# A change to a kernel

A Trainium2 kernel in raw Bass. Each change is traced through the code before it is run; then its result is given, and at the end why.

## The inputs

From the reference program:

~~~python
D_MODEL = 2048
BATCH = 1
SEQ = 512
DEPTH = 2
N_MIXERS = 4
MIX_WIDTH = D_MODEL
GROUP_WIDTH = MIX_WIDTH // N_MIXERS
HEAD_DIM = 128
N_HEADS = GROUP_WIDTH // HEAD_DIM
GLA_DK = HEAD_DIM // 2
GLA_DV = HEAD_DIM
GLA_RANK = 16
GLA_GATE_NORM = 16.0
GLA_CHUNK = 64
SWA_KV_HEADS = N_HEADS // 2
SWA_WINDOW = 128
DIFF_DQK = HEAD_DIM // 2
DIFF_BLOCK = 128
GDN_CONV = 4
GDN_CHUNK = 64
NORM_EPS = 1e-6
PROJ_SIZES = (
    N_HEADS * GLA_DK, N_HEADS * GLA_DK, N_HEADS * GLA_DV, GLA_RANK, GROUP_WIDTH,
    N_HEADS * HEAD_DIM, SWA_KV_HEADS * HEAD_DIM, SWA_KV_HEADS * HEAD_DIM, GROUP_WIDTH,
    N_HEADS * 2 * DIFF_DQK, N_HEADS * 2 * DIFF_DQK, N_HEADS * HEAD_DIM, GROUP_WIDTH,
    3 * GROUP_WIDTH, N_HEADS, N_HEADS, GROUP_WIDTH,
)
PROJ_WIDTH = 7192
kernel_name = "hybrid_parallel_heads_gla_swa_diff_gdn"
_drawn_inputs = setup_inputs
def setup_inputs(seed: int = 0) -> dict:
    key = jax.random.key(seed)
    ks = jax.random.split(key, 20)
    f32 = jnp.float32
    nrm = lambda k, shape: jax.random.normal(k, shape, f32)
    dt = jnp.exp(jax.random.uniform(ks[17], (DEPTH, N_HEADS), f32) * (math.log(0.1) - math.log(0.001)) + math.log(0.001))
    return {
        'x': nrm(ks[0], (BATCH, SEQ, D_MODEL)),
        'norm_g': 1.0 + 0.02 * nrm(ks[1], (DEPTH, D_MODEL)),
        'w_in': nrm(ks[2], (DEPTH, D_MODEL, PROJ_WIDTH)) * D_MODEL ** -0.5,
        'w_out': nrm(ks[3], (DEPTH, MIX_WIDTH, D_MODEL)) * MIX_WIDTH ** -0.5,
        'gla_w_lr2': nrm(ks[4], (DEPTH, GLA_RANK, N_HEADS * GLA_DK)) * GLA_RANK ** -0.5,
        'gla_b_lr2': 0.1 * nrm(ks[5], (DEPTH, N_HEADS * GLA_DK)),
        'gla_norm_g': 1.0 + 0.02 * nrm(ks[6], (DEPTH, GLA_DV)),
        'swa_q_norm_g': 1.0 + 0.02 * nrm(ks[7], (DEPTH, HEAD_DIM)),
        'swa_k_norm_g': 1.0 + 0.02 * nrm(ks[8], (DEPTH, HEAD_DIM)),
        'swa_sinks': nrm(ks[9], (DEPTH, N_HEADS)),
        'diff_q_norm_g': 1.0 + 0.02 * nrm(ks[10], (DEPTH, DIFF_DQK)),
        'diff_k_norm_g': 1.0 + 0.02 * nrm(ks[11], (DEPTH, DIFF_DQK)),
        'diff_lambda': 0.1 * nrm(ks[12], (DEPTH, 4, DIFF_DQK)),
        'diff_subln_g': 1.0 + 0.02 * nrm(ks[13], (DEPTH, HEAD_DIM)),
        'gdn_conv_w': nrm(ks[14], (DEPTH, GDN_CONV, 3 * GROUP_WIDTH)) * GDN_CONV ** -0.5,
        'gdn_A_log': jnp.log(jax.random.uniform(ks[15], (DEPTH, N_HEADS), f32, 1.0, 16.0)),
        'gdn_dt_bias': dt + jnp.log(-jnp.expm1(-dt)),
        'gdn_norm_g': 1.0 + 0.02 * nrm(ks[16], (DEPTH, HEAD_DIM)),
    }
def setup_inputs(seed=0):
    import zlib
    import numpy as np
    out = dict(_drawn_inputs(seed))
    spreads = {}
    factors = {'gla_b_lr2': 3.2,
     'gla_norm_g': 6.782,
     'swa_q_norm_g': 8.0,
     'swa_k_norm_g': 8.0,
     'diff_q_norm_g': 8.0,
     'diff_k_norm_g': 8.0,
     'diff_lambda': 4.35,
     'diff_subln_g': 8.0,
     'gdn_norm_g': 7.168,
     'swa_sinks': 64.0}
    for name, (base, spread) in spreads.items():
        noise = np.random.default_rng([zlib.crc32(name.encode()), seed]).standard_normal(out[name].shape)
        drawn = base * np.exp(spread * noise) if base else spread * noise
        out[name] = __import__('jax').numpy.asarray(drawn.astype(out[name].dtype))
    for name, factor in factors.items():
        out[name] = (out[name] * factor).astype(out[name].dtype)
    return out
~~~

## The kernel

This version passes the check below. Parts that the changes do not touch are left out, as marked.

~~~python
import math
from contextlib import ExitStack
import concourse.bass as bass
import numpy as np
from concourse import mybir
F32 = mybir.dt.float32
F32R = mybir.dt.float32r
U8 = mybir.dt.uint8
ALU = mybir.AluOpType
ACT = mybir.ActivationFunctionType
AX = mybir.AxisListType
P = 128
# ... lines 13 to 16 left out
HEADS, HD, DK = 4, 128, 64
CH = 64
# ... lines 19 to 23 left out
OFF = dict(aq=0, av=512, alr=1024, az=1040, bq=1552, bkv=2064, bz=2576, cq=3088, ck=3600, cv=4112, cz=4624,
           dq=5136, dk=5648, dv=6160, dbeta=6672, da=6676, dz=6680)
# ... lines 26 to 38 left out
SLOT = dict(dq=4, dk=5, dv=8, dz=3, bz=4, az=5, aq=6, av=7, bq=11, bkv=9, cq=3, ck=11, cv=12, cz=5)
# ... lines 40 to 43 left out
CONV = dict(dq=10, dk=11, dv=12)
# ... lines 45 to 52 left out
BLK = 32
GAP = 9
class Steps:
    def __init__(self, sem, steps, before=0):
        self.sem, self.steps, self.before = sem, steps, before
# ... lines 58 to 72 left out
    return [fmt + x for x in out] if fmt else out
T = range(TILES)
H = range(HEADS)
SUBST = range(BLK - 2, 0, -1)
TWOS = range(TILES // 2)
def gdn_pe():
    out = []
# ... lines 80 to 86 stand in the diff
def gdn_act():
    out = []
    for u in TWOS:
        a, b = 2 * u, 2 * u + 1
        out += [f"{t}.{x}" for t in (a, b) for x in "sqk ex lnk rk irk".split()]
# ... lines 92 to 98 stand in the diff
    out = ["0.kn", "1.kn"] + [f"{t}.dx{h}" for t in (0, 1) for h in H]
    for u in TWOS:
        a, b = 2 * u, 2 * u + 1
        out += [f"{a}.{x}" for x in "red ke nb ei".split()]
# ... lines 103 to 114 stand in the diff
        out += [f"{b}.{x}" for x in "rn0 rn1 rn2 rn qs".split()] + [f"{a}.redo", f"{a}.mo"] + ([f"{a+2}.kn"] if u + 1 < len(TWOS) else []) + [f"{b}.w"]
        out += [f"{a}.{x}" for x in y] + ([f"{b}.s{x}" for x in ("0", "1", "2", "")] if b < TILES - 1 else [])
        out += [f"{b}.o"] + ([f"{b+2}.dx{h}" for h in H] + [f"{b+2}.kn"] if u + 1 < len(TWOS) else [])
    return out + [f"{TILES-1}.{x}" for x in ["redo", "mo"] + y]
QUADS = range(P // BLK)
def gla_pe():
    out = []
# ... lines 122 to 124 left out
def gla_act():
    out = []
    for t in T:
        out += [f"{t}.{x}" for x in "abs e l eb enb gate".split()]
        out += [f"{m}.{x}" for m in ([t - 1] if t else []) + ([t] if t == TILES - 1 else []) for x in "sqo0 sqo1 lno ro".split()]
    return out
def gla_dve():
    out = []
    for t in T:
        out += [f"{t}.{x}" for x in "g gh gl qd ki".split() + [f"qk{r}{c}" for r in QUADS for c in QUADS]]
        out += [f"{t}.d{j}{c}" for j in range(2) for c in QUADS] + [f"{t}.at0", f"{t}.at1"]
        out += ([f"{t-1}.redo"] + [f"{t-1}.y{h}" for h in H] if t else [])
        out += [f"{t}.{x}" for x in ("u0 s00 s01 u1 s10 s11" if t < TILES - 1 else "u0 s00 s01").split()]
        out += [f"{t}.g3"]
    return out + [f"{TILES-1}.{x}" for x in "redo y0 y1 y2 y3".split()]
def swa_pe():
    out = []
    for t in T:
        out += ([f"{t-1}.pv"] if t else []) + [f"{t}.{x}" for x in "s0 s1 pt0 pt1".split()]
    return out + [f"{TILES-1}.pv"]
def swa_act():
    return [f"{t}.{x}" for t in T for x in ("gate p0 p1 p2 p3 es" if t else "gate p0 p1 p2 p3 es PT0").split()]
def swa_dve():
    out = []
    for t in T:
        out += [f"{t}.{x}" for x in ("b0 b1 b2 b3" if t == 0 else "b0 b1 b2 b3 cm").split()]
        out += [f"{t}.{x}" for x in "mx mxs nm es g3 den rd".split()]
        out += [f"{t}.{x}" for x in ("PT1 y0 y1 y2 y3" if t == 0 else "PTp PTo y0 y1 y2 y3").split()]
    return out
TURNED = "k0 k1".split()
NORM_ACT = "ck lnc rc".split()
NORM_DVE = "redc ck".split()
SWA_NORM_ACT = names("sq", T) + ["lnq", "rq", "sk", "lnk", "rk"] + names("gq", H) + names("sc", T) + ["lnc", "rc"]
# ... lines 158 to 191 left out
def hybrid_trunk(nc, x, wstream, wsmall, pcol, prow, wlr, cf, masks, out, rows, hops):
    ctx = ExitStack()
    with ctx:
# ... lines 195 to 198 left out
        slots = sb("slots", [P, SLOTS, TILES, GW])
# ... lines 200 to 232 left out
        def unit(n, k):
            return slot(n)[:, k].rearrange("p (h c) -> p h c", h=HEADS)
        gen = [general[:, i].rearrange("p (h c) -> p h c", h=HEADS) for i in range(2)]
        ident = cf_sb[:, 0:128]
        upto, after, upto_all, after_all = (cf_sb[:, 128 * i:128 * i + 128] for i in range(1, 5))
# ... lines 238 to 251 left out
        banks = ctx.enter_context(nc.psum_tensor("mix", [P, 4, GW], F32))
        mix = [banks[:, i] for i in range(4)]
        mh = [m.rearrange("p (h c) -> p h c", h=HEADS) for m in mix]
        U = dict(S=unit(8, 0), W=unit(8, 1), R=(unit(8, 3), unit(7, 3)), QS=(unit(8, 2), gen[1]),
                 KE=(unit(9, 0), unit(9, 1)), QK=(unit(9, 2), unit(9, 3)), NT=(unit(7, 0), unit(7, 1)),
                 EX=(unit(6, 0), unit(6, 1)), EI=(unit(6, 2), unit(6, 3)), TT=(unit(13, 0), unit(13, 1)))
        U["QN"] = U["EI"] + (gen[1], unit(9, 1))
        U["SQ"] = slot(13)[:, 2:4].rearrange("p a (h c) -> p (a h) c", h=HEADS)
        two_tt = slot(13)[:, 0:2].rearrange("p a (h c) -> p (a h) c", h=HEADS)
# ... lines 261 to 275 stand in the diff
                   redo=general[:, 0, 64 * i + 28:64 * i + 32], mo=general[:, 0, 64 * i + 32:64 * i + 36])
              for i in range(2)]
        s12 = slot(12).rearrange("p a b -> p (a b)")
        s13 = slot(13).rearrange("p a b -> p (a b)")
        V = dict(T0=s12[:, 128:384], G=s12[:, 384:640], EB=s12[:, 640:896],
                 ENB=s13[:, 512:768], EBT=s12[:, 0:128].rearrange("p (j q c) -> p j q c", j=2, q=2),
                 QD=s13[:, 0:256], KI=s13[:, 256:512],
                 GH=halves[:, 0:256], GL=halves[:, 256:512], UPTO=halves[:, 512:640],
                 QKT=(s12[:, 1536:2048], s12[:, 1024:1536]), GATE=unit(13, 3), SQO=gen[1], AT=gen[0],
# ... lines 285 to 287 left out
        W = dict(QT=slot(QT_SLOT), KT=s6[:, 0:1024].rearrange("p (g n) -> p g n", g=2), GATE=unit(6, 3),
# ... lines 289 to 294 left out
        Z = dict(S=((f10[0], f10[1]), (f10[2], f10[3])), WT=(unit(4, 0), unit(4, 1)), OS=unit(4, 2), SQO=unit(4, 3),
# ... lines 296 to 298 left out
                 GATE=unit(13, 0))
# ... lines 300 to 356 left out
        CONV_DVE = Steps(sem("conv_dve"), [x for c in ("dq", "dk", "dv") for b in range(5)
                                           for x in ([f"{c}{b}{s}" for s in ("t2", "t1", "t0")] if b < 4 else []) +
                                           ([f"{c}{b-1}mul"] if b else [])])
        CONV_ACT = Steps(sem("conv_act"), [x for c in ("dq", "dk", "dv")
                                           for x in [f"{c}{b}t3" for b in range(4)] + [f"{c}{b}" for b in range(4)]])
        D_PE = Steps(sem("gdn_pe"), gdn_pe())
        D_ACT = Steps(sem("gdn_act"), gdn_act())
        D_DVE = Steps(sem("gdn_dve"), gdn_dve())
# ... lines 365 to 460 left out
        def _(pe):
# ... lines 462 to 482 left out
            def project(l, q, kt0, kts, act_kt, turned=False, ahead=None, mixer=None, stages=1, skip=0,
                        spread=1.0, last_of=True):
                slots_n, given = int(spread * 2 * (kts - skip)), 0
                for k in range(kts):
# ... lines 487 to 494 left out
                    for b in range(4):
                        if k == 0:
                            pe.wait_ge(acc_free, acc_free_value(l, q, b))
                        c = slice(b * P, b * P + P)
# ... lines 499 to 515 left out
                assert not mixer or given == stages
                if mixer and last_of:
                    for _ in mixer:
                        pass
            def gdn(l):
                q, k, v = (slot(CONV[c]) for c in ("dq", "dk", "dv"))
                def quarters():
                    for x in range(2):
# ... lines 524 to 530 stand in the diff
                    last.then_inc(D_PE.sem, D_PE.one(step))
                def dve_at(step):
                    pe.wait_ge(D_DVE.sem, D_DVE.at(l, step))
                def act_at(step):
                    pe.wait_ge(D_ACT.sem, D_ACT.at(l, step))
                def products(t, bank, lhsT, rhs, step):
                    for h in H:
                        last = nc.tensor.matmul(mh[bank][:, h], lhsT[:, h], rhs[:, h], start=True, stop=True)
                    done(f"{t}.{step}", last)
                for u in TWOS:
                    a, b = 2 * u, 2 * u + 1
                    ka, qa, kb, qb = (s[:, :, t * P:t * P + P] for t in (a, b) for s in (k, q))
                    if u:
                        dve_at(f"{a-1}.o")
# ... lines 545 to 551 left out
                    products(a, 0, ka, qa, "kq")
                    products(b, 1, kb, qb, "kq")
                    yield
                    for _ in range(GAP):
                        yield
                    dve_at(f"u{u}.in{P // BLK - 1}")
                    plain()
                    for x, n, h, js, j, rs_, r, ns in quarters():
# ... lines 560 to 571 stand in the diff
                                                start=True, stop=True)
                    done(f"u{u}.q", last)
# ... lines 574 to 603 stand in the diff
                    dve_at(f"{a}.w")
                    products(a, 1, U["KE"][0], U["W"], "s")
                    products(a, 0, U["QK"][0], U["W"], "o")
                    yield
                    dve_at(f"{a}.s")
                    products(b, 2, kb, U["S"], "ks")
                    products(b, 3, qb, U["S"], "qs")
                    yield
                    dve_at(f"{a}.o")
                    dve_at(f"{b}.rn")
                    products(b, 0, U["TT"][1], U["R"][1], "tr")
                    yield
                    dve_at(f"{b}.w")
# ... lines 617 to 620 left out
            def gla(l, t):
# ... lines 622 to 624 left out
                else:
                    pe.wait_ge(D_DVE.sem, D_DVE.at(l, f"{TILES-1}.y3"))
                pe.wait_ge(wlr_in, l * 16 + 16)
                nc.tensor.matmul(mix[1][:, 0:256], smT[:, t * P:t * P + P], wlr_sb[:, :],
# ... lines 629 to 631 left out
                for part in ("GH", "GL"):
                    last = nc.tensor.matmul(mix[0][:, 0:256], V["UPTO"], V[part],
# ... lines 634 to 637 left out
                def from_state(t):
                    pe.wait_ge(A_DVE.sem, A_DVE.at(l, f"{t}.s11" if t < TILES - 1 else f"{t}.s01"))
                    for h in H:
                        b, p = slice(DK * (h % 2), DK * (h % 2) + DK), h // 2
                        for j in range(2):
                            r = slice(CH * j, CH * j + CH)
                            last = nc.tensor.matmul(mh[3 - h % 2][r, h ^ 1], V["QKT"][t % 2][b, P * p + CH * j:P * p + CH * j + CH],
# ... lines 645 to 668 left out
                if t:
                    pe.wait_ge(A_DVE.sem, A_DVE.at(l, f"{t-1}.y3"))
# ... lines 671 to 676 left out
            def swa(l, t):
# ... lines 678 to 693 left out
                else:
                    yield
                    pe.wait_ge(A_DVE.sem, A_DVE.at(l, f"{TILES-1}.y3"))
# ... lines 697 to 700 left out
                else:
                    pe.wait_ge(B_DVE.sem, B_DVE.at(l, f"{t-1}.y3"))
# ... lines 703 to 712 left out
                for i in range(2):
# ... lines 714 to 716 left out
                    last.then_inc(B_PE.sem, B_PE.one(f"{t}.pt{i}"))
# ... lines 718 to 721 left out
            def dif(l, t):
# ... lines 723 to 726 left out
                def long_scores(g):
# ... lines 728 to 731 left out
                    else:
                        pe.wait_ge(B_DVE.sem, B_DVE.at(l, f"{TILES-1}.y3"))
# ... lines 734 to 761 left out
                        last = nc.tensor.transpose(mh[2][:, h], Z["S"][h // 2][0][:, 256 * (h % 2):256 * (h % 2) + P],
                                                   ident)
# ... lines 764 to 810 left out
            def turn_y(l):
                pe.wait_ge(C_DVE.sem, C_DVE.at(l, "0.y3"))
# ... lines 813 to 869 left out
        def _(act):
# ... lines 871 to 913 left out
            def w_hi_first(g):
# ... lines 915 to 918 left out
                for k in range(2):
                    if g == 0:
                        act.wait_ge((first_raw_in, raw_in[0])[k], 16)
                    nc.scalar.activation(w_hi[:, g % HI, k], w_raw[:, g % RAW, k], ACT.Copy).then_inc(hi_made, 1)
# ... lines 923 to 937 left out
            for l in range(DEPTH):
# ... lines 939 to 982 left out
                nc.scalar.activation(decs[:, :, :, :].rearrange("p a t h -> p (a t h)"), mix[3][:, 0:48], ACT.Exp) \
# ... lines 984 to 986 left out
                conv_gate("dv")
# ... lines 988 to 990 left out
                def out_scale(t):
                    mo = gs[t % 2]["mo"]
                    act.wait_ge(D_DVE.sem, D_DVE.at(l, f"{t}.mo"))
                    nc.scalar.activation(mo, mo, ACT.Ln).then_inc(D_ACT.sem, D_ACT.one(f"{t}.lno"))
                    act.wait_ge(D_ACT.sem, D_ACT.at(l, f"{t}.lno"))
                    nc.scalar.activation(mo, mo, ACT.Exp, scale=-0.5).then_inc(D_ACT.sem, D_ACT.one(f"{t}.ro"))
                def gdn():
                    w = lambda st, step: act.wait_ge(st.sem, st.at(l, step))
                    s = lambda step: (D_ACT.sem, D_ACT.one(step))
                    def natural(t):
                        G = gs[t % 2]
                        w(D_DVE, f"{t}.kn")
                        nc.scalar.activation(U["SQ"][:, 4:8], U["KE"][t % 2], ACT.Square).then_inc(*s(f"{t}.sqk"))
                        w(D_DVE, f"{t}.dx3")
                        nc.scalar.activation(U["EX"][t % 2], U["EX"][t % 2], ACT.Exp).then_inc(*s(f"{t}.ex"))
                        w(D_DVE, f"{t}.red")
                        nc.scalar.activation(G["lnk"], G["ss"][:, 4:8], ACT.Ln, bias=eps_t[:, :]) \
                            .then_inc(*s(f"{t}.lnk"))
                        w(D_ACT, f"{t}.lnk")
                        nc.scalar.activation(G["rk"], G["lnk"], ACT.Exp, scale=-1.0).then_inc(*s(f"{t}.rk"))
                        nc.scalar.activation(G["irk"], G["lnk"], ACT.Exp, scale=0.5).then_inc(*s(f"{t}.irk"))
                    def q_squares(t):
                        w(D_DVE, f"{t}.qn")
                        nc.scalar.activation(U["QN"][t], U["QN"][t], ACT.Square).then_inc(*s(f"{t}.sqq"))
                    for u in TWOS:
                        a, b = 2 * u, 2 * u + 1
                        natural(a)
                        yield
                        natural(b)
                        yield
                        for t in (a, b):
                            x = t % 2
                            w(D_DVE, f"{t}.nt3")
# ... lines 1024 to 1031 stand in the diff
                        yield
                        for i in range(GAP):
                            yield
                            if u == 0 and i < TILES:
                                if i == 0:
# ... lines 1037 to 1053 stand in the diff
                        w(D_DVE, f"{a}.o")
                        nc.scalar.activation(U["W"], U["QS"][0], ACT.Square).then_inc(*s(f"{a}.sqo"))
                        yield
                        yield
                        out_scale(a)
                        yield
                        w(D_DVE, f"{b}.o")
                        nc.scalar.activation(U["W"], U["QS"][1], ACT.Square).then_inc(*s(f"{b}.sqo"))
                        yield
                delta = gdn()
                for c, n in GDN_STAGES.items():
                    for _ in range(n - 1):
                        next(delta)
                    if c == "bz":
                        act.wait_ge(D_DVE.sem, D_DVE.at(l, f"{TILES-1}.g3"))
                    if c == "aq":
                        act.wait_ge(D_DVE.sem, D_DVE.at(l, f"{TILES-1}.qk"))
# ... lines 1071 to 1084 left out
                for t in T:
# ... lines 1086 to 1088 left out
                    nc.scalar.activation(V["T0"], mix[1][:, 0:256], ACT.Abs).then_inc(*s("abs"))
# ... lines 1090 to 1094 left out
                    nc.scalar.activation(V["EB"], mix[0][:, 0:256], ACT.Exp, scale=1.0 / 16).then_inc(*s("eb"))
                    nc.scalar.activation(V["ENB"], mix[0][:, 0:256], ACT.Exp, scale=-1.0 / 16).then_inc(*s("enb"))
# ... lines 1097 to 1100 left out
                    for m in ([t - 1] if t else []) + ([t] if t == TILES - 1 else []):
# ... lines 1102 to 1105 left out
                        for i in range(2):
                            nc.scalar.activation(V["SQO"][:, i::2], mh[3 - i][:, 1 - i::2], ACT.Square) \
                                .then_inc(A_ACT.sem, A_ACT.one(f"{m}.sqo{i}"))
                        act.wait_ge(A_DVE.sem, A_DVE.at(l, f"{m}.redo"))
                        nc.scalar.activation(sa, ss[:, 0:4], ACT.Ln, bias=eps_t[:, :], scale=1.0 / HD) \
                            .then_inc(A_ACT.sem, A_ACT.one(f"{m}.lno"))
                        act.wait_ge(A_ACT.sem, A_ACT.at(l, f"{m}.lno"))
                        nc.scalar.activation(sa, sa, ACT.Exp, scale=-0.5).then_inc(A_ACT.sem, A_ACT.one(f"{m}.ro"))
# ... lines 1114 to 1168 left out
                def hop_back(t):
                    act.wait_ge(hop_out, 32 * (TILES * l + t + 1))
                    for i, c in enumerate(("cq", "ck")):
                        for r in range(P // BLK):
                            to = (ws[:, :], slot(SLOT[c])[:, t])[i]
# ... lines 1174 to 1182 left out
                act.wait_ge(A_DVE.sem, A_DVE.at(l, f"{TILES-1}.y3"))
# ... lines 1184 to 1224 left out
                act.wait_ge(B_DVE.sem, B_DVE.at(l, f"{TILES-1}.y3"))
# ... lines 1226 to 1236 left out
                def dif_scale(t):
                    act.wait_ge(C_DVE.sem, C_DVE.at(l, f"{t}.redo"))
                    nc.scalar.activation(stat[:, 44:48], ss[:, 0:4], ACT.Ln, bias=eps_t[:, :], scale=1.0 / HD) \
                        .then_inc(C_ACT.sem, C_ACT.one(f"{t}.lno"))
                    act.wait_ge(C_ACT.sem, C_ACT.at(l, f"{t}.lno"))
                    nc.scalar.activation(stat[:, 44:48], stat[:, 44:48], ACT.Exp, scale=-0.5) \
                        .then_inc(C_ACT.sem, C_ACT.one(f"{t}.ro"))
                for t in back:
# ... lines 1245 to 1269 left out
                    if t == 0:
                        w(C_PE, "t")
                        nc.scalar.activation(Z["WTS"][:, 0:HEADS], mh[2], ACT.Copy).then_inc(*s("wT"))
# ... lines 1273 to 1281 left out
                    nc.scalar.activation(Z["SQO"], Z["OS"], ACT.Square).then_inc(*s("sqo"))
# ... lines 1283 to 1300 left out
        def _(dve):
# ... lines 1302 to 1356 left out
            def gate(St, l, t, Zs, tmp):
                dve.wait_ge({id(D_DVE): D_ACT, id(A_DVE): A_ACT, id(B_DVE): B_ACT, id(C_DVE): C_ACT}[id(St)].sem,
# ... lines 1359 to 1379 left out
            for l in range(DEPTH):
# ... lines 1381 to 1397 left out
                dve.tensor_tensor(smT[0:SMALL_ROWS, :], mix[0][0:SMALL_ROWS, :], rrow[0:SMALL_ROWS, :], ALU.mult).then_inc(*si("smT"))
# ... lines 1399 to 1424 left out
                def decayed(t):
                    for h in H:
                        dve.tensor_scalar(U["EX"][t % 2][:, h], unit(5, t)[:, h], glog[:, t, h:h + 1], 0.0,
                                          ALU.subtract, ALU.min).then_inc(D_DVE.sem, D_DVE.one(f"{t}.dx{h}"))
# ... lines 1429 to 1439 left out
                gw = lambda st, step: dve.wait_ge(st.sem, st.at(l, step))
                gi = lambda step: (D_DVE.sem, D_DVE.one(step))
                def turned_tile(c, t, dst, step):
                    src = slot(CONV[c])[:, :, t * P:t * P + P].rearrange("p h (r c) -> p h r c", c=BLK)
                    for r in range(P // BLK):
                        for f in range(P // BLK):
                            rs_, fs = slice(BLK * r, BLK * r + BLK), slice(BLK * f, BLK * f + BLK)
                            last = dve.transpose(dst[rs_, :, fs], src[fs, :, r])
                    last.then_inc(*gi(f"{t}.{step}"))
# ... lines 1449 to 1487 left out
                dve.memset(two_tt, 0.0).then_inc(*si("zero_tt"))
# ... lines 1489 to 1491 left out
                def gdn_mean(t):
                    G = gs[t % 2]
                    gw(D_ACT, f"{t}.sqo")
                    dve.reduce_sum(G["redo"], U["W"], AX.X).then_inc(*gi(f"{t}.redo"))
                    gw(D_DVE, f"{t}.redo")
                    dve.scalar_tensor_tensor(G["mo"], G["redo"], 1.0 / HD, G["cq"], ALU.mult, ALU.add) \
                        .then_inc(*gi(f"{t}.mo"))
                def gdn_out(t):
# ... lines 1500 to 1502 left out
                    for h in H:
                        dve.scalar_tensor_tensor(gz[:, h], U["QS"][t % 2][:, h], gs[t % 2]["mo"][:, h:h + 1], gz[:, h],
                                                 ALU.mult, ALU.mult).then_inc(*gi(f"{t}.y{h}"))
                def sums_of(t):
                    G, x = gs[t % 2], t % 2
                    gw(D_ACT, f"{t}.sqk")
                    dve.reduce_sum(G["ss"][:, 4:8], U["SQ"][:, 4:8], AX.X).then_inc(*gi(f"{t}.red"))
                    if t < TILES - 1:
                        gw(S_ACT, "decs")
                        dve.tensor_tensor(U["KE"][x], U["KE"][x], cols(decs[:, 1, t]), ALU.mult) \
                            .then_inc(*gi(f"{t}.ke"))
                def q_sums(t):
                    G = gs[t % 2]
                    gw(D_ACT, f"{t}.sqq")
                    dve.reduce_sum(G["ss"][:, 0:4], U["QN"][t], AX.X).then_inc(*gi(f"{t}.redq"))
                    gw(D_DVE, f"{t}.redq")
                    dve.tensor_scalar(G["cq"], G["ss"][:, 0:4], EPS, EPS * HD, ALU.add, ALU.mult) \
                        .then_inc(*gi(f"{t}.cq"))
                def gates_of(t):
                    G, x = gs[t % 2], t % 2
                    gw(D_ACT, f"{t}.irk")
                    dve.tensor_tensor(G["nb"], nbeta[:, t], G["rk"], ALU.mult).then_inc(*gi(f"{t}.nb"))
                    dve.tensor_tensor(U["EI"][x], U["EX"][x], heads(upto_all), ALU.mult).then_inc(*gi(f"{t}.ei"))
                def gram(t):
# ... lines 1527 to 1529 left out
                    for h in H:
                        dve.scalar_tensor_tensor(U["NT"][x][:, h], mh[2 + x][:, h], G["nb"][:, h:h + 1],
                                                 U["EX"][x][:, h], ALU.mult, ALU.mult).then_inc(*gi(f"{t}.nt{h}"))
                def masked(t):
                    gw(D_PE, f"{t}.kq")
                    gw(D_DVE, f"{t}.ei")
                    dve.tensor_tensor(U["QK"][t % 2], mh[t % 2], U["EI"][t % 2], ALU.mult).then_inc(*gi(f"{t}.qk"))
                def values_of(t):
                    R = U["R"][t % 2]
                    gw(D_DVE, f"{t}.vn")
                    dve.scalar_tensor_tensor(R, R, 1.0 if t else -1.0, cols(gs[t % 2]["irk"]),
                                             ALU.mult, ALU.mult).then_inc(*gi(f"{t}.r"))
                def old_state(t):
                    R = U["R"][t % 2]
                    gw(D_PE, f"{t}.ks")
                    gw(D_DVE, f"{t}.r")
                    for h in H:
                        dve.scalar_tensor_tensor(R[:, h], mh[2][:, h], decs[:, 0, t, h:h + 1], R[:, h],
                                                 ALU.mult, ALU.subtract).then_inc(*gi(f"{t}.{('rn0', 'rn1', 'rn2', 'rn')[h]}"))
                    gw(D_PE, f"{t}.qs")
                    dve.tensor_tensor(U["QS"][t % 2], mh[3], cols(decs[:, 0, t]), ALU.mult).then_inc(*gi(f"{t}.qs"))
                def new_values(t):
                    gw(D_PE, f"{t}.tr")
                    dve.tensor_tensor(U["W"], mh[0], cols(gs[t % 2]["nb"]), ALU.mult).then_inc(*gi(f"{t}.w"))
                def new_state(t):
                    gw(D_PE, f"{t}.s")
                    if t:
                        for h in H:
                            dve.scalar_tensor_tensor(U["S"][:, h], U["S"][:, h], decs[:, 2, t, h:h + 1], mh[1][:, h],
                                                     ALU.mult, ALU.add).then_inc(*gi(f"{t}.{('s0', 's1', 's2', 's')[h]}"))
                    else:
                        dve.tensor_copy(U["S"], mh[1]).then_inc(*gi(f"{t}.s"))
                def outputs(t):
                    gw(D_PE, f"{t}.o")
                    if t:
                        gw(D_DVE, f"{t}.qs")
                        dve.tensor_tensor(U["QS"][t % 2], mh[0], U["QS"][t % 2], ALU.add).then_inc(*gi(f"{t}.o"))
                    else:
                        dve.tensor_copy(U["QS"][0], mh[0]).then_inc(*gi(f"{t}.o"))
                def block_inverse(u):
                    gw(D_ACT, f"{2*u+1}.cut{P // BLK - 1}")
                    dve.tensor_tensor(N_blk, N_blk, after_blk.unsqueeze(1).broadcast_to([P, 8, BLK]), ALU.mult) \
                        .then_inc(*gi(f"u{u}.up"))
                    gw(D_DVE, f"u{u}.up")
                    dve.tensor_tensor(Y_blk, N_blk, diag_blk.unsqueeze(1).broadcast_to([P, 8, BLK]), ALU.add) \
                        .then_inc(*gi(f"u{u}.first"))
                    done = "first"
                    for i in SUBST:
                        n = BLK - 1 - i
                        gw(D_DVE, f"u{u}.{done}")
                        nc.vector.stream_shuffle(row_blk[:, :, 0:n], Y_blk[:, :, i + 1:], [i] * BLK) \
                            .then_inc(*gi(f"u{u}.row{i}"))
                        gw(D_DVE, f"u{u}.row{i}")
                        dve.tensor_tensor(part_blk[:, :, 0:n], row_blk[:, :, 0:n],
                                          N_blk[:, :, i:i + 1].broadcast_to([P, 8, n]), ALU.mult) \
                            .then_inc(*gi(f"u{u}.part{i}"))
                        gw(D_DVE, f"u{u}.part{i}")
                        dve.tensor_tensor(Y_blk[:, :, i + 1:], part_blk[:, :, 0:n], Y_blk[:, :, i + 1:], ALU.add) \
                            .then_inc(*gi(f"u{u}.sum{i}"))
                        done = f"sum{i}"
                    gw(D_DVE, f"u{u}.{done}")
                    for i in range(P // BLK):
                        r, c = slice(BLK * i, BLK * i + BLK), BLK * i % CH
                        dve.transpose(X2_cols[r, :, c:c + BLK], Y_blk[r]).then_inc(*gi(f"u{u}.in{i}"))
                gw(CONV_DVE, "dv3mul")
                for u in TWOS:
                    a, b = 2 * u, 2 * u + 1
                    sums_of(a)
                    gates_of(a)
                    if u:
                        gdn_mean(a - 1)
                    sums_of(b)
                    dve.memset(X2_cols, 0.0).then_inc(*gi(f"u{u}.xi"))
                    gates_of(b)
                    gram(a)
# ... lines 1605 to 1610 stand in the diff
                    if u:
                        gdn_out(a - 1)
# ... lines 1613 to 1629 stand in the diff
                        old_state(a)
                    new_values(a)
                    new_state(a)
                    outputs(a)
                    if u + 1 < len(TWOS):
                        decayed(a + 2)
                    q_sums(a)
# ... lines 1637 to 1639 left out
                    if u + 1 < len(TWOS):
                        turned_tile("dk", a + 2, U["KE"][0], "kn")
# ... lines 1642 to 1646 left out
                    if u + 1 < len(TWOS):
                        decayed(b + 2)
                        turned_tile("dk", b + 2, U["KE"][1], "kn")
                gdn_mean(TILES - 1)
                gdn_out(TILES - 1)
                dve.wait_ge(D_DVE.sem, D_DVE.at(l, f"{TILES-1}.y3"))
                dve.memset(V["S"][:, 0], 0.0).then_inc(A_DVE.sem, A_DVE.one("zero_s"))
                dve.memset(V["AT"], 0.0).then_inc(A_DVE.sem, A_DVE.one("zero_a"))
                dve.tensor_copy(V["UPTO"], upto).then_inc(A_DVE.sem, A_DVE.one("upto"))
                def swa_queries():
# ... lines 1657 to 1662 left out
                    for r in range(P // BLK):
                        for f in range(P // BLK):
                            rs_, fs = slice(BLK * r, BLK * r + BLK), slice(BLK * f, BLK * f + BLK)
# ... lines 1666 to 1694 left out
                def turn_bz(t, rows):
                    dve.wait_ge(B_DVE.sem, B_DVE.at(l, f"{t}.y3"))
# ... lines 1697 to 1716 left out
                def outputs(t):
                    gz = slot(SLOT["az"])[:, t].rearrange("p (h c) -> p h c", h=HEADS)
                    dve.wait_ge(A_ACT.sem, A_ACT.at(l, f"{t}.ro"))
# ... lines 1720 to 1723 left out
                for t in T:
# ... lines 1725 to 1742 left out
                    for r in QUADS:
                        for c in QUADS:
                            rows, cs = slice(BLK * r, BLK * r + BLK), slice(BLK * c, BLK * c + BLK)
                            dve.transpose(turned[cs, :, rows], both[rows, :, cs]).then_inc(*s(f"qk{r}{c}"))
# ... lines 1747 to 1761 left out
                    for j in range(2 if t < TILES - 1 else 1):
# ... lines 1763 to 1765 left out
                        dve.tensor_tensor(new, mh[j][:, 0:2], old, ALU.add).then_inc(*s(f"u{j}"))
# ... lines 1767 to 1818 left out
                for t in T:
# ... lines 1820 to 1858 left out
                    else:
                        dve.tensor_copy(W["PT"][:, 2:4, 0:P],
                                        mix[1][:, :].rearrange("p (h c) -> p h c", h=2)[:, :, 0:P]).then_inc(*s("PT1"))
# ... lines 1862 to 1873 left out
                def turn_cz(t):
                    dve.wait_ge(C_DVE.sem, C_DVE.at(l, f"{t}.y3"))
# ... lines 1876 to 1897 left out
                def dif_sum(t):
                    dve.wait_ge(C_ACT.sem, C_ACT.at(l, f"{t}.sqo"))
                    dve.reduce_sum(ss[:, 0:4], Z["SQO"], AX.X).then_inc(C_DVE.sem, C_DVE.one(f"{t}.redo"))
                def dif_out(t):
                    gz = slot(SLOT["cz"])[:, t].rearrange("p (h c) -> p h c", h=HEADS)
                    dve.wait_ge(C_ACT.sem, C_ACT.at(l, f"{t}.ro"))
# ... lines 1904 to 1907 left out
                for t in back:
# ... lines 1909 to 1916 left out
                                dve.scalar_tensor_tensor(Z["S"][g][m][:, 256 * i:256 * i + n],
                                                         dist[:, 384 - P * t:384 - P * t + n], -SLOPES_C[h],
                                                         mix[2 * g + m][:, 256 * i:256 * i + n], ALU.mult, ALU.add) \
# ... lines 1920 to 1934 left out
                            dve.scalar_tensor_tensor(Z["S"][g][0][:, c], Z["S"][g][1][:, c], stat[:, 24 + h:25 + h],
                                                     Z["S"][g][0][:, c], ALU.mult, ALU.add).then_inc(*s(f"w{h}"))
# ... lines 1937 to 2000 left out
                    dve.tensor_tensor(Z["OS"], mh[3], cols(stat[:, 16:24:2]), ALU.mult).then_inc(*s("os"))
# ... lines 2002 to 2092 left out
~~~

## The check

Each version is built for the chip and then run in the instruction-level simulator with its race detector on. The run must end, and the outputs must be finite and agree with the reference within bounds. A version can fail by a data race, a semaphore race, a deadlock, NaN or inf, wrong values, a read of memory that it has not written, or a refusal by the build. The simulator fills memory that was never written with NaN and refuses most reads of bytes that still belong to an earlier tile.

## Change 1, to the kernel above

~~~diff
--- before.py
+++ after.py
@@ -80,7 +80,7 @@
     for u in TWOS:
         a, b = 2 * u, 2 * u + 1
         out += [f"{a}.kk", f"{b}.kk", f"{a}.kq", f"{b}.kq"]
-        out += [f"u{u}.{x}" for x in ("y", "tx", "q", "fin")]
+        out += [f"u{u}.{x}" for x in ("y", "q", "fin")]
         out += ([f"{a}.ks", f"{a}.qs"] if u else []) + [f"u{u}.pt", f"{a}.tr", f"{a}.s", f"{a}.o", f"{b}.ks", f"{b}.qs"]
         out += [f"{b}.tr"] + ([f"{b}.s"] if b < TILES - 1 else []) + [f"{b}.o"]
     return out
@@ -92,7 +92,9 @@
         out += [f"{t}.cut{i}" for t in (a, b) for i in range(P // BLK)] + ([f"{t}.gate" for t in T] if u == 0 else [])
         if u:
             out += [f"{a-1}.lno", f"{a-1}.ro"]
-        out += [f"u{u}.y", f"u{u}.y7", f"u{u}.tt0", f"{a}.sqq", f"u{u}.tt2", f"{b}.sqq", f"{a}.sqo", f"{a}.lno", f"{a}.ro", f"{b}.sqo"]
+        out += [f"u{u}.xt{i}{r}" for i in range(P // BLK) for r in range(2)] + [f"u{u}.y"]
+        out += [f"u{u}.td{i}" for i in range(P // BLK)] + [f"u{u}.y70", f"u{u}.y71", f"{a}.sqq", f"u{u}.pt0", f"u{u}.pt1"]
+        out += [f"{b}.sqq", f"{a}.sqo", f"{a}.lno", f"{a}.ro", f"{b}.sqo"]
     return out + [f"{TILES-1}.lno", f"{TILES-1}.ro"]
 def gdn_dve():
     y = "y0 y1 y2 y3".split()
@@ -103,12 +105,12 @@
         if u:
             out += [f"{a-1}.redo", f"{a-1}.mo"]
         out += [f"{b}.red"] + ([f"{b}.ke"] if b < TILES - 1 else []) + [f"u{u}.xi", f"{b}.nb", f"{b}.ei"]
-        out += [f"{t}.nt{h}" for t in (a, b) for h in H] + [f"{a}.qk", f"{b}.qk", f"u{u}.up", f"u{u}.first"]
+        out += [f"{t}.nt{h}" for t in (a, b) for h in H] + [f"{a}.qk", f"{b}.qk", f"u{u}.xz", f"u{u}.up", f"u{u}.first"]
         out += [f"u{u}.{x}{i}" for i in SUBST for x in ("row", "part", "sum")]
         out += [f"u{u}.in{i}" for i in range(P // BLK)] + [f"{a}.vn", f"{a}.r"]
         out += [f"{a-1}.{x}" for x in y] if u else [f"{t}.g3" for t in T]
-        out += [f"u{u}.xt", f"{b}.vn", f"u{u}.x", f"{a}.qn"]
-        out += [f"u{u}.tt1", f"{b}.r", f"{b}.qn"] + ([f"{a}.{x}" for x in "rn0 rn1 rn2 rn qs".split()] if u else []) + [f"{a}.w"]
+        out += [f"{a}.qn", f"u{u}.x", f"u{u}.tb1", f"u{u}.tb3", f"{b}.vn"]
+        out += [f"{b}.r", f"{b}.qn"] + ([f"{a}.{x}" for x in "rn0 rn1 rn2 rn qs".split()] if u else []) + [f"{a}.w"]
         out += ([f"{a}.s{h}" for h in range(3)] if u else []) + [f"{a}.s", f"{a}.o"]
         out += [f"{a+2}.dx{h}" for h in H] if u + 1 < len(TWOS) else []
         out += [f"{t}.{x}" for t in (a, b) for x in ("redq", "cq")]
@@ -261,15 +263,15 @@
         X2 = slot(13)[:, 2].rearrange("p (n r c) -> p n r c", n=4, r=2)
         X2_by_r = slot(13)[:, 2].rearrange("p (n r c) -> p r n c", n=4, r=2)
         X2_cols = slot(13)[:, 2].rearrange("p (n c) -> p n c", n=8)
-        XT2 = unit(7, 2)
+        XT2 = U["R"][1]
         N_blk, Y_blk = (slot(7)[:, 2, 8 * BLK * i:8 * BLK * (i + 1)].rearrange("p (n c) -> p n c", n=8) for i in range(2))
         row_blk, part_blk = (mix[2 + i][:, 0:8 * BLK].rearrange("p (n c) -> p n c", n=8) for i in range(2))
         Y2 = slot(13)[:, 3].rearrange("p (j c) -> p j c", j=2)
         Y7 = slot(7)[CH:P, 2].rearrange("p (n c) -> p n c", n=8)
         y_out = banks[:, 2:4, 0:256]
         p_out = banks[:, 2:4, 256:512]
-        end_fin = mix[0].rearrange("p (n c) -> p n c", n=8)
-        end_pt = mix[1].rearrange("p (n c) -> p n c", n=8)
+        end_y7 = mix[1][:, 0:256].rearrange("p (h c) -> p h c", h=HEADS)
+        end_pt = mix[1][:, 256:512].rearrange("p (h c) -> p h c", h=HEADS)
         gs = [dict(ss=general[:, 0, 64 * i:64 * i + 8], lnk=general[:, 0, 64 * i + 8:64 * i + 12],
                    rk=general[:, 0, 64 * i + 12:64 * i + 16], irk=general[:, 0, 64 * i + 16:64 * i + 20],
                    nb=general[:, 0, 64 * i + 20:64 * i + 24], cq=general[:, 0, 64 * i + 24:64 * i + 28],
@@ -524,7 +526,7 @@
                         for g in range(2):
                             for j in range(2):
                                 for r in range(2):
-                                    n = 2 * g + x
+                                    n = 2 * x + g
                                     yield (x, n, 2 * g + r, slice(CH * j, CH * j + CH), j, slice(CH * r, CH * r + CH), r,
                                            slice(CH * n, CH * n + CH))
                 def done(step, last):
@@ -560,12 +562,8 @@
                         last = nc.tensor.matmul(y_out[rs_, j, ns], U["NT"][x][js, h, js], X2[js, n, r],
                                                 start=True, stop=True)
                     done(f"u{u}.y", last)
-                    for n in range(4):
-                        last = nc.tensor.transpose(mh[1][:, n], X2[:, n].rearrange("p r c -> p (r c)"), ident)
-                    done(f"u{u}.tx", last)
                     yield
                     act_at(f"u{u}.y")
-                    dve_at(f"u{u}.xt")
                     plain()
                     for x, n, h, js, j, rs_, r, ns in quarters():
                         last = nc.tensor.matmul(p_out[js, r, ns], XT2[rs_, n, js], Y2[rs_, j, ns],
@@ -574,30 +572,25 @@
                     yield
                     dve_at(f"u{u}.x")
                     plain()
-                    for x in range(2):
-                        for h in H:
-                            n, r = 2 * (h // 2) + x, h % 2
-                            for j in range(2):
-                                js = slice(CH * j, CH * j + CH)
-                                nc.tensor.matmul(end_fin[js, 4 * x + h], X2[js, n, r], ident[js, js],
-                                                 start=True, stop=True)
-                            last = nc.tensor.matmul(end_pt[CH:P, 4 * x + h], U["NT"][x][0:CH, h, CH:P], X2[0:CH, n, r],
-                                                    start=True, stop=True)
+                    for h in H:
+                        for x in range(2):
+                            last = nc.tensor.matmul(end_y7[CH * x:CH * x + CH, h], U["NT"][x][0:CH, h, CH:P],
+                                                    X2_cols[0:CH, 4 * x + h], start=True, stop=True)
                     done(f"u{u}.fin", last)
                     if u:
                         products(a, 2, ka, U["S"], "ks")
                         products(a, 3, qa, U["S"], "qs")
                     yield
-                    act_at(f"u{u}.y7")
-                    dve_at(f"u{u}.tt1")
+                    act_at(f"u{u}.y71")
+                    dve_at(f"u{u}.tb3")
                     plain()
-                    for x in range(2):
-                        for h in H:
-                            last = nc.tensor.matmul(end_pt[0:CH, 4 * x + h], Y7[:, 4 * x + h],
+                    for h in H:
+                        for x in range(2):
+                            last = nc.tensor.matmul(end_pt[CH * x:CH * x + CH, h], Y7[:, 4 * x + h],
                                                     U["TT"][x][CH:P, h, CH:P], start=True, stop=True)
                     done(f"u{u}.pt", last)
                     yield
-                    act_at(f"u{u}.tt2")
+                    act_at(f"u{u}.pt1")
                     dve_at(f"{a}.rn" if u else f"{a}.r")
                     products(a, 0, U["TT"][0], U["R"][0], "tr")
                     yield
@@ -1024,8 +1017,7 @@
                             for i in range(P // BLK):
                                 r = slice(BLK * i, BLK * i + BLK)
                                 nc.scalar.activation(
-                                    N_blk[r].rearrange("p (g x r) c -> p g x r c", g=2, x=2)[:, :, x],
-                                    U["NT"][x][r, :, r].rearrange("p (g r) c -> p g r c", g=2), ACT.Copy) \
+                                    N_blk[r, 4 * x:4 * x + 4], U["NT"][x][r, :, r], ACT.Copy) \
                                     .then_inc(*s(f"{t}.cut{i}"))
                         if u:
                             out_scale(a - 1)
@@ -1037,17 +1029,31 @@
                                     act.wait_ge(acc_free, acc_free_after(l, CHUNKS.index("dz"), 3))
                                 nc.scalar.activation(slot(SLOT["bz"])[:, i], slot(SLOT["dz"])[:, i], ACT.Tanh) \
                                     .then_inc(*s(f"{i}.gate"))
+                        w(D_DVE, f"u{u}.sum{SUBST[-1]}")
+                        by_r = Y_blk.rearrange("p (n r) c -> p r n c", r=2)
+                        for i in range(P // BLK):
+                            for r in range(2):
+                                to = CH * r + BLK * (i % 2)
+                                nc.scalar.activation(XT2[to:to + BLK, :, BLK * i:BLK * i + BLK],
+                                                     by_r[BLK * i:BLK * i + BLK, r], ACT.Copy) \
+                                    .then_inc(*s(f"u{u}.xt{i}{r}"))
                         w(D_PE, f"u{u}.y")
                         nc.scalar.activation(Y2, y_out, ACT.Copy).then_inc(*s(f"u{u}.y"))
+                        for i in range(P // BLK):
+                            r = slice(BLK * i, BLK * i + BLK)
+                            nc.scalar.activation(two_tt[r, :, r], Y_blk[r], ACT.Copy).then_inc(*s(f"u{u}.td{i}"))
                         yield
                         yield
                         w(D_PE, f"u{u}.fin")
-                        nc.scalar.activation(Y7, end_pt[CH:P], ACT.Copy).then_inc(*s(f"u{u}.y7"))
-                        nc.scalar.activation(two_tt[0:CH, :, 0:CH], end_fin[0:CH], ACT.Copy).then_inc(*s(f"u{u}.tt0"))
+                        for x in range(2):
+                            nc.scalar.activation(Y7[:, 4 * x:4 * x + 4], end_y7[CH * x:CH * x + CH], ACT.Copy) \
+                                .then_inc(*s(f"u{u}.y7{x}"))
                         q_squares(a)
                         yield
                         w(D_PE, f"u{u}.pt")
-                        nc.scalar.activation(two_tt[0:CH, :, CH:P], end_pt[0:CH], ACT.Copy).then_inc(*s(f"u{u}.tt2"))
+                        for x in range(2):
+                            nc.scalar.activation(two_tt[0:CH, 4 * x:4 * x + 4, CH:P], end_pt[CH * x:CH * x + CH],
+                                                 ACT.Copy).then_inc(*s(f"u{u}.pt{x}"))
                         q_squares(b)
                         yield
                         yield
@@ -1605,6 +1611,8 @@
                     gram(b)
                     masked(a)
                     masked(b)
+                    gw(D_DVE, f"{b}.nt3")
+                    dve.memset(XT2, 0.0).then_inc(*gi(f"u{u}.xz"))
                     block_inverse(u)
                     turned_tile("dv", a, U["R"][0], "vn")
                     values_of(a)
@@ -1613,17 +1621,19 @@
                     else:
                         for t in T:
                             gate(D_DVE, l, t, slot(SLOT["dz"])[:, t], slot(SLOT["bz"])[:, t])
-                    gw(D_PE, f"u{u}.tx")
-                    dve.tensor_copy(XT2, mh[1]).then_inc(*gi(f"u{u}.xt"))
-                    turned_tile("dv", b, U["R"][1], "vn")
+                    if u:
+                        gw(D_DVE, f"{a-1}.y3")
+                    turned_tile("dq", a, U["QN"][a], "qn")
                     gw(D_PE, f"u{u}.q")
                     plain()
                     dve.copy_predicated(X2_by_r, m_x[LEVELS - 1][:, 0:CH].unsqueeze(1).unsqueeze(1)
                                         .broadcast_to([P, 2, 4, CH]),
                                         p_out.rearrange("p r (n c) -> p r n c", n=4)).then_inc(*gi(f"u{u}.x"))
-                    turned_tile("dq", a, U["QN"][a], "qn")
-                    gw(D_PE, f"u{u}.fin")
-                    dve.tensor_copy(two_tt[CH:P, :, CH:P], end_fin[CH:P]).then_inc(*gi(f"u{u}.tt1"))
+                    gw(D_DVE, f"u{u}.x")
+                    for i in (1, 3):
+                        dve.transpose(two_tt[BLK * (i - 1):BLK * i, :, BLK * i:BLK * i + BLK],
+                                      X2_cols[BLK * i:BLK * i + BLK, :, 0:BLK]).then_inc(*gi(f"u{u}.tb{i}"))
+                    turned_tile("dv", b, U["R"][1], "vn")
                     values_of(b)
                     turned_tile("dq", b, U["QN"][b], "qn")
                     if u:
~~~

### Trace

1. The hunks, in order.
 - PE list: `tx` goes.
 - ACT list: `xt{i}{r}` (8), `td{i}` (4), `y70 y71`, `pt0 pt1` come in; `y7 tt0 tt2` go.
 - DVE list: `xz`, `tb1`, `tb3` come in; `xt`, `tt1` go; `qn` of a moves before `x`, `vn` of b after `tb3`.
 - Views: `XT2` moves from unit(7,2) to `U["R"][1]` = unit(7,3); `end_y7` and `end_pt` are the two column halves of bank 1; bank 0 is no longer used here.
 - `quarters`: n = 2x+g.
 - PE: no transposes, no `fin` identity products; `fin` and `pt` write partitions 64x of bank 1.
 - ACT: straight cut, eight copies to XT2, four to the diagonal of two_tt, split copies of Y7 and pt.
 - DVE: memset of XT2, two off-diagonal transposes, new order.

2. Relabelling. Head h = 2g+r, so 2n+r = 4x+2g+r = 4x+h. The cut writes `N_blk[r, 4 * x:4 * x + 4]` from `NT[x][r, :, r]`, both [32,4,32], at column 4x+h. X2 as (n r c) and X2_cols as (n c) agree. For x=1, h=3: n=3, r=1, column 7. `X2_cols[0:CH, 4 * x + h]` and `U["NT"][x]` name the same head. Y2 and p_out use the same n on both sides. This closes.

3. Does XT2 hold the transpose that tx gave? The old value is XT2[64r+c, n, p] = X2[p, n, r, c]. `in{i}` gives X2[32i+a, n, r, 32(i%2)+b] = Y_blk[32i+b, 2n+r, a]. Thus XT2[64r+32(i%2)+b, n, 32i+a] must be Y_blk[32i+b, 2n+r, a]. The copy has `to = CH * r + BLK * (i % 2)`, columns 32i, input `by_r[BLK*i.., r]`: equal. For i=0, r=0: rows 0–31, columns 0–31. For i=3, r=1: rows 96–127, columns 96–127. The off-diagonal blocks that q reads come from the memset `xz`. Shapes are [32,4,32] on both sides, starting on quadrant boundaries.

4. Are the memset, copies and reads of XT2 ordered? DVE issues `xz` before `up`; ACT waits for `sum1`, a later count on D_DVE. PE waits `act_at(u.y)`, after all eight xt, and so sees xz through ACT. DVE then waits for `u.q` before `turned_tile("dv", b, U["R"][1], "vn")`. At u=1 the earlier R[1] was read by PE in `1.tr`, which `new_values(1)` waited for. The users of slot 7 before u=0 are in left-out lines; nothing printed conflicts.

5. TT contents. The old code put X2 transposed on the two 64-blocks. Its 32-wide diagonal block i is X2's block transposed, which is Y_blk[32i..]: `two_tt[r, :, r]` from `Y_blk[r]`, correct. The remaining block of lower X2 is rows 32i, columns 0:32 of its half for i=1,3. `tb` transposes it to rows 32(i-1), columns 32i: i=1 gives (0:32, 32:64), i=3 gives (64:96, 96:128). The other blocks are zero from `dve.memset(two_tt, 0.0)`, and nothing writes them afterwards. Is X2 lower triangular? The inverse fills `Y_blk[:, :, i + 1:]` from row i after the `after_blk` mask, so Y is upper and X2, its block transpose, is lower. The mask m_x is in left-out lines, but a lower X2 needs it on exactly that block. `gw(u.x)` precedes tb, which covers the read after the write of X2.

6. fin and pt. fin: K is partitions 0–63 for both operands, M = 64, output at 64x. For x=0, ACT copies partitions 0–63 to Y7 at 64–127, [64,4,64] each; x=1 stays at 64. pt: Y7 and TT both start at 64; the outputs go to end_pt at 0 and 64, then ACT copies them to `two_tt[0:CH, 4x:4x+4, CH:P]`. pt needs td2, td3 (before y71) and tb3: both waits stand. For u=0 `a.tr` waits on DVE only for `0.r`, ahead of tb1 in the new list; is tb1 seen? PE has already waited for `tb3` before pt, so yes. td0 and td1 precede pt1.

7. PSUM banks. Bank 1: masked(b) reads it before in3, for which PE waits; fin writes; ACT reads y70 and y71; pt is held by `act_at(y71)`; ACT reads pt0 and pt1; `a.s` comes after `act_at(pt1)`. The Trainium skill's PSUM page makes any two engines on one bank and quadrant a collision, whatever the columns; these waits keep them apart. Banks 2 and 3: q waits for ACT's y, and ks and qs wait for `u.x`. Each fin or pt product is a single start=True product, so clearing written-bits in the bank costs no partial sum; the pt products leave the already copied end_y7 data unneeded.

8. Semaphore counts. The ACT code runs xt00..xt31, y, td0..3, y70, y71, sqq a, pt0, pt1, sqq b, sqo: the list's order. DVE runs nt, qk, qk, xz, up ... in3, vn a, r a, y or g3, qn a, x, tb1, tb3, vn b, r b, qn b: the list's order. PE without tx matches. The yields per stage are unchanged on PE and ACT. ACT's new wait on sum1 needs DVE, which by then needs only the earlier ACT cuts and PE's kk and kq; no cycle.

9. The moved `qn`. QN[0] = EI[0], last read by masked(0) long before. QN[2] = gen[1] = QS[1]: gdn_out(1) reads it just before, and the new `gw(D_DVE, f"{a-1}.y3")` closes that. ACT's sqo read of it was waited for in gdn_mean. The dq source in slot 10 is not rewritten in the printed lines, and `dv3mul` came earlier.

10. Y7 overlays Y_blk in partitions 64–127: y71 writes unit(7,2) columns 256:512, which td2 and td3 read. Does anything order them? At u=1 `w(D_PE, u.fin)` goes back only to ACT's `u.y`, ahead of td, so no semaphore does. Both are on ACT. The Trainium skill's pages describe ACT as a strict FIFO queue, and the stale case they measure is a read after a write, not a write after an older read. Here three instructions and a wait on the PE chain td2's and td3's reads ahead of y71 in the stream. No stale value follows, but a detector stricter than queue order could object. Other readers close: DVE's `in` reads precede PE's y, hence fin; the xt reads precede `u.y`. At u=1, DVE's write of Y_blk waits for cut3, after td in ACT's queue.

11. Weighing. Algebra, shapes, counts and bank waits all close. The riskiest access is y71's write over Y_blk after td3, held at u=1 by ACT's queue order alone; the riskiest cross-engine one is XT2 in R[1], closed by `gw(D_PE, f"u{u}.q")` before `turned_tile("dv", b, ...)`. The forecast is a pass, with a data race as the main alternative.

Verdict before the run: it passes the check (chance of passing: 72 in 100).

### Result

The version failed with a data race.

~~~text
RaceCondition: Single-core race (core 0)
WRITE(slots) without proper synchronization with prior op READ(slots) which is Activation instruction #188, but this WRITE is only synchronized with Activation instructions through #185.
Prior Instruction I-12162 : ACT Activation out=[dt.float32@slots_set+1462336:[[22528, 32], [128, 8], [1, 32]]] in=[dt.float32@slots_set+1451264:[[22528, 32], [1, 256]], 0, 1, 0] func=ActivationFunctionType.Copy  update:S[gdn_act]++1
Current Instruction I-12166 : ACT Activation out=[dt.float32@slots_set+1451264:[[22528, 64], [1, 256]]] in=[dt.float32@mix_set+131584:[[2048, 64], [1, 256]], 0, 1, 0] func=ActivationFunctionType.Copy  update:S[gdn_act]++1
~~~

## Trying a fix

Step 10 found this fault: the prior read, Activation #188, is `td2` of `Y_blk`; the write at 1451264 is `y71`. `u.fin` covers only `u.y`, #185. Queue order is insufficient; ACT must wait for `td3`, which covers `td2`, before writing `Y7`.

~~~diff
--- before.py
+++ after.py
@@ -1046,4 +1046,5 @@
                         yield
                         w(D_PE, f"u{u}.fin")
+                        w(D_ACT, f"u{u}.td{P // BLK - 1}")
                         for x in range(2):
                             nc.scalar.activation(Y7[:, 4 * x:4 * x + 4], end_y7[CH * x:CH * x + CH], ACT.Copy) \
~~~

The wait for `td3` completes all four diagonal copies before `y70` and `y71`, so both reads of `Y_blk` precede the overwrite. It adds no increment, and `td3` needs nothing later than itself, so neither a wrong count nor a deadlock should follow. The early `xz` memset of `XT2` rests partly on left-out users of slot 7 and could still hide a race. The algebra and the other printed waits close, which favours a pass. Chance of passing: 86 in 100.

The patched version passed the check.

The pass confirms that ordering `td3` before the `Y7` copies closes the reported race and that the check finds no second fault behind it; the patched version was not run on a chip. The wait is real order and cures the fault. It also holds `y70`, which writes the `N_blk` half that no `td` copy reads; a wait just before `y71` should do, but was not tried.

## Why change 1 failed

The message supplies the rule: this check does not count program order on ACT, so an overwrite needs a wait or an explicit drain that covers the older read. Before the change no ACT copy read `Y_blk`; its last readers under that name were DVE's `in` transposes, which `u.fin` covered through PE.

On a chip harm is unlikely: the Trainium skill's TensorE page calls ACT strict FIFO.

The trace in hindsight. Step 10 went wrong. It found the exact pair and saw that "no semaphore does" order them. It noted that "a detector stricter than queue order could object", but let "Both are on ACT" and strict FIFO decide the forecast.

The printed code argued otherwise: ACT waits on its own `lnk` before `rk` and on its own `lno` before `ro`, and DVE does so throughout the block inverse. Those are reads after writes, but they show that this kernel buys same-engine order with semaphores. The change itself does so for a write after an older read: `gw(D_DVE, f"{a-1}.y3")`, which step 9 read rightly, makes DVE wait for its own read of `QS[1]` before `qn` overwrites it.

Step 10 also miscounted its "three instructions and a wait": at u=1, besides the wait, `td3` and `y70` stand between `td2` and `y71`, and only `y70` between `td3` and `y71`. Step 11 ranked the access first yet still forecast a pass on queue order alone.

To carry over. When a change adds reads of a buffer that the same engine later overwrites, under whatever name, check that some semaphore wait or an explicit drain before the overwrite covers the last of those reads; a wait through another engine reaches back only to what that engine had waited for, and this checker does not accept queue order on ACT.
